# A change to a kernel

A Trainium2 kernel in Tile. Each change is traced through the code before it is run; then its result is given, and at the end why.

## The inputs

From the reference program:

~~~python
D_MODEL = 1024
BATCH = 1
SEQ = 2048
DEPTH = 1
GRID_W = 64
CTX_LEN = 256
D_MIX = D_MODEL
C_CONV = D_MIX // 2
CONV_K = 31
N_HEADS = 8
QK_NOPE = 64
QK_ROPE = 32
V_DIM = 64
Q_LORA = 384
KV_LORA = 256
D_FF = 2816
FFN_K = 3
Q_BLOCK = 128
ROPE_THETA = 10000.0
LN_EPS = 1e-5
ALPHA = (2 * DEPTH) ** 0.25
BETA = (8 * DEPTH) ** -0.25
D_IN = 2 * C_CONV + Q_LORA + KV_LORA + QK_ROPE
SOFTMAX_SCALE = (QK_NOPE + QK_ROPE) ** -0.5
kernel_name = 'hybrid_conformer_mla_convffn_prefix_ctx'
_drawn_inputs = setup_inputs
def setup_inputs(seed: int = 0) -> dict:
    key = jax.random.key(seed)
    ks = jax.random.split(key, 32)
    L = DEPTH
    def nrm(k, shape, s):
        return s * jax.random.normal(k, shape, jnp.float32)
    return {
        'x': nrm(ks[0], (BATCH, SEQ, D_MODEL), 1.0),
        'c': nrm(ks[1], (BATCH, D_MODEL), 1.0),
        'ctx': nrm(ks[2], (BATCH, CTX_LEN, D_MODEL), 1.0),
        'c_ctx': nrm(ks[3], (D_MODEL,), 1.0),
        'w_ada': nrm(ks[4], (L, D_MODEL, 6 * D_MODEL), D_MODEL ** -0.5),
        'b_ada': nrm(ks[5], (L, 6 * D_MODEL), 0.02),
        'w_in': nrm(ks[6], (L, D_MODEL, D_IN), D_MODEL ** -0.5),
        'conv_dw_w': nrm(ks[7], (L, CONV_K, C_CONV), CONV_K ** -0.5),
        'conv_dw_b': nrm(ks[8], (L, C_CONV), 0.02),
        'conv_ln_g': 1.0 + nrm(ks[9], (L, C_CONV), 0.05),
        'conv_ln_b': nrm(ks[10], (L, C_CONV), 0.02),
        'q_norm_g': 1.0 + nrm(ks[11], (L, Q_LORA), 0.05),
        'w_uq': nrm(ks[12], (L, Q_LORA, N_HEADS * (QK_NOPE + QK_ROPE)), Q_LORA ** -0.5),
        'kv_norm_g': 1.0 + nrm(ks[13], (L, KV_LORA), 0.05),
        'w_ukv': nrm(ks[14], (L, KV_LORA, N_HEADS * (QK_NOPE + V_DIM)), KV_LORA ** -0.5),
        'w_o': nrm(ks[15], (L, D_MIX, D_MODEL), BETA * D_MIX ** -0.5),
        'b_o': nrm(ks[16], (L, D_MODEL), 0.02),
        'ln1_g': 1.0 + nrm(ks[17], (L, D_MODEL), 0.05),
        'ln1_b': nrm(ks[18], (L, D_MODEL), 0.02),
        'w_up': nrm(ks[19], (L, D_MODEL, 2 * D_FF), D_MODEL ** -0.5),
        'ffn_dw_w': nrm(ks[20], (L, FFN_K, 2 * D_FF), FFN_K ** -0.5),
        'ffn_dw_b': nrm(ks[21], (L, 2 * D_FF), 0.02),
        'w_down': nrm(ks[22], (L, D_FF, D_MODEL), BETA * D_FF ** -0.5),
        'b_down': nrm(ks[23], (L, D_MODEL), 0.02),
        'ln2_g': 1.0 + nrm(ks[24], (L, D_MODEL), 0.05),
        'ln2_b': nrm(ks[25], (L, D_MODEL), 0.02),
    }
def setup_inputs(seed=0):
    import zlib
    import numpy as np
    out = dict(_drawn_inputs(seed))
    spreads = {}
    factors = {'ctx': 8.0,
     'c_ctx': 3.424,
     'b_ada': 3.515,
     'conv_dw_b': 8.0,
     'conv_ln_g': 7.313,
     'conv_ln_b': 37.085,
     'q_norm_g': 8.0,
     'w_uq': 3.331,
     'kv_norm_g': 8.0,
     'b_o': 5.384,
     'ln1_b': 2.825,
     'ffn_dw_b': 7.625,
     'b_down': 5.432,
     'ln2_b': 2.812}
    for name, (base, spread) in spreads.items():
        noise = np.random.default_rng([zlib.crc32(name.encode()), seed]).standard_normal(out[name].shape)
        drawn = base * np.exp(spread * noise) if base else spread * noise
        out[name] = __import__('jax').numpy.asarray(drawn.astype(out[name].dtype))
    for name, factor in factors.items():
        out[name] = (out[name] * factor).astype(out[name].dtype)
    return out
~~~

## The kernel

This version passes the check below. Parts that the changes do not touch are left out, as marked.

~~~python
import math
from contextlib import ExitStack
import numpy as np
import concourse.bass as bass
import concourse.tile as tile
from concourse import mybir
from concourse.masks import make_identity
from concourse._compat import with_exitstack
F32 = mybir.dt.float32
F32R = mybir.dt.float32r
F16 = mybir.dt.float16
AF = mybir.ActivationFunctionType
# ... lines 13 to 15 left out
DRAM = bass.MemoryType.DRAM
P = 128
D = 1024
KB = D // P
SEQ = 2048
NT = SEQ // P
# ... lines 22 to 29 left out
FF = 2816
NF = FF // P
NFH = NF // 2
EPS = 1e-5
ALPHA = 2.0 ** 0.25
SCALE = 96.0 ** -0.5
SHIFT = 14.0 * math.log(2.0)
HT = SEQ // 2
VH = 272
PC = (("", "", "", "ABC"),) * 4
DRS = ((4, 4, 3, 3), (4, 3, 3, 3), (0, 0, 0, 0))
DRQ = (7, 18)
P2D = (0, 1, 1)
PB = (2, 4, 3)
KN = (1152, 1664, 4)
LFB = 4
WQB = 9
# ... lines 47 to 53 stand in the diff
OPL = 1
WS0 = 2
OPV = (((0, 1, 2), (0, 1, 2)), ((), (0, 1, 2, 3)))
LNC = 9
MAN = ("PE", "Activation")
MANA = "all"
MANW = ("PE", "Activation")
MANU = ("DVE",)
MAND = ("SP", "Activation")
OI = (3, 12)
CTS = 4
CY = 2
W5C = 11
W5D = (2, 2, 2)
W5E = (1, 1, 2)
@with_exitstack
def layer(ctx, tc, t, out):
    nc = tc.nc
    V, S, G, T = nc.vector, nc.scalar, nc.gpsimd, nc.tensor
    dma = nc.sync.dma_start
    adma = nc.scalar.dma_start
    def pool(es, name, bufs=1, space=None, side=None):
# ... lines 76 to 81 left out
    def sub_lo(eng, lo, full, hi):
        eng.tensor_tensor(lo, full, hi.bitcast(F32), op=ALU.subtract)
    def mm3(ps, lh, ll, rh, rl, first, last):
        T.matmul(ps, lhsT=lh, rhs=rh, start=first, stop=False)
        T.matmul(ps, lhsT=lh, rhs=rl, start=False, stop=False)
        T.matmul(ps, lhsT=ll, rhs=rh, start=False, stop=last)
    const = pool(ctx, "const")
    dram = pool(ctx, "dram", space=DRAM)
# ... lines 90 to 92 left out
    G.memset(mhalf, -0.5)
    ones = const.tile([P, P], F32, name="ones")
    G.memset(ones, 1.0)
# ... lines 96 to 104 left out
    stats_m = const.tile([P, NT, 2], F32, name="stats_m")
    rv_c = const.tile([P, 4], F32, name="rv_c")
    sc_c = const.tile([P, 4], F32, name="sc_c")
    G_c = const.tile([P, KB], F32, name="G_c")
    B_c = const.tile([P, KB], F32, name="B_c")
    d_lat = dram.tile([6, P, NKEY], F32, name="d_lat")
    d_q = dram.tile([NH, P, SEQ], F32, name="d_q")
    d_k = dram.tile([4, P, NKEY], F32, name="d_k")
    d_conv = dram.tile([4, P, SEQ], F32, name="d_conv")
    d_h2 = dram.tile([KB, P, SEQ], F32, name="d_h2")
    d_r2 = dram.tile([SEQ, D], F32, name="d_r2")
    d_attn = dram.tile([SEQ, NH, 64], F32, name="d_attn")
    d_vv = dram.tile([NH, P, NKB, 130], F16, name="d_vv")
    d_vec = dram.tile([2, P, D], F32, name="d_vec")
    d_v = dram.tile([4, P, 2, HT], F32, name="d_v")
    d_act = dram.tile([NF, P, SEQ], F32, name="d_act")
    d_b = dram.tile([2, 4, 4, P, 512], F32, name="d_b")
# ... lines 122 to 127 stand in the diff
        G.tensor_tensor(r, r, mhalf[:, 0:n], op=ALU.pow)
        return r
    def bn(pl, src, nchunk, mv):
        st = pl.tile([P, nchunk, 6], F32, tag="bnst", name="bnst", bufs=4)
        w = 512
        for i in range(nchunk):
            V.bn_stats(st[:, i, :], src[:, i * w:(i + 1) * w])
        V.bn_aggr(mv, st)
    e1 = ExitStack()
    ps1 = pool(e1, "ps1", space=PSUM)
    def ptile(name):
        return ps1.tile([P, 512], F32, tag="a", name=name, bufs=8)
    s2 = const.tile([P, KB, 2], F32, name="s2")
    S.activation(s2, c_col, AF.Silu)
    rst = const.tile([P, NT + 2], F32, name="rst")
    conv_es = ExitStack()
# ... lines 144 to 155 left out
    def x_load(n):
        src = t["ctx"][(n - NT) * P:(n - NT + 1) * P, :] if n >= NT else t["x"][n * P:(n + 1) * P, :]
        xts[n] = p1b.tile([P, D], F32, tag="xt", name="xt", bufs=3)
        dma(xts[n], src)
    def x_stats(n):
        bn(p1, xts[n], 2, mvx[:, n, :])
        V.tensor_scalar(rst[:, n:n + 1], mvx[:, n, 1:2], EPS, None, op0=ALU.add)
        G.tensor_tensor(rst[:, n:n + 1], rst[:, n:n + 1], mhalf[:, 0:1], op=ALU.pow)
    def x_norm(n):
        V.tensor_scalar(xts[n], xts[n], mvx[:, n, 0:1], rst[:, n:n + 1], op0=ALU.subtract, op1=ALU.mult)
    tx = {}
    def t_x(n):
        tx[n] = [ptile("xtr"), ptile("xtr")]
        for k in range(KB):
            T.transpose(tx[n][k // 4][:, (k % 4) * P:(k % 4 + 1) * P], xts[n][:, k * P:(k + 1) * P], ident)
    man1 = ExitStack()
    def region(m):
# ... lines 173 to 175 left out
        elif m:
# ... lines 177 to 185 left out
    def split_x(n, hf=None):
        if hf != 1:
            xs[n] = [p1b.tile([P, KB, P], F32R, tag=nm, name=nm, bufs=2) for nm in ("xh", "xl")]
        sl = slice(0, KB) if hf is None else slice(4 * hf, 4 * hf + 4)
        V.tensor_copy(xs[n][0][:, sl], xf[n][:, sl])
        sub_lo(G, xs[n][1][:, sl], xf[n][:, sl], xs[n][0][:, sl])
# ... lines 192 to 197 left out
    def mod_rows(c0, ps):
        pt = ptile("padt")
        mrow = p1.tile([P, 6 * P], F32, tag="z", name="mrow", bufs=2)[0:2, 0:512]
        S.copy(mrow, ps[0:2, :])
        yield
        for i in range(4):
            T.transpose(pt[:, 2 * i:2 * i + 2], mrow[:, i * P:(i + 1) * P], ident[0:2, 0:2])
# ... lines 205 to 209 left out
    dacc = [cvp.tile([P, 772], F32, tag="cyy", name="dacc", bufs=4)[:, 0:512] for _ in range(2)]
    for ci, c0 in enumerate((0, D, 512)):
        ps = ptile("pada")
        for k in range(KB):
            w = t2k("wada")
            dma(w, t["w_ada"][k * P:(k + 1) * P, c0:c0 + 512])
            T.matmul(ps[0:2, :], lhsT=s2[:, k, :], rhs=w, start=(k == 0), stop=(k == KB - 1))
            if mr is not None and k == 1:
                next(mr)
# ... lines 219 to 223 left out
            if k % 3 == 2:
                kd = ci * 2 + k // 3
                if kd < KB:
                    w = cvp.tile([P, 512], F32, tag="chn", name="wadad", bufs=3)
                    dma(w, t["w_ada"][kd * P:(kd + 1) * P, 1536:2048])
                    for m in range(2):
                        if kd == 0:
                            V.tensor_scalar(dacc[m], w, s2[:, kd, m:m + 1], None, op0=ALU.mult)
                        else:
                            V.scalar_tensor_tensor(dacc[m], w, s2[:, kd, m:m + 1], dacc[m], op0=ALU.mult, op1=ALU.add)
        mr = mod_rows(c0, ps)
        next(mr)
# ... lines 236 to 240 left out
    for kd in range(6, KB):
        w = cvp.tile([P, 512], F32, tag="chn", name="wadad", bufs=3)
        dma(w, t["w_ada"][kd * P:(kd + 1) * P, 1536:2048])
        for m in range(2):
            V.scalar_tensor_tensor(dacc[m], w, s2[:, kd, m:m + 1], dacc[m], op0=ALU.mult, op1=ALU.add)
    t_x(order[1])
    pt = ptile("padt")
    for i in range(4):
        for m in range(2):
            T.matmul(pt[:, 2 * i + m:2 * i + m + 1], lhsT=dacc[m][:, i * P:(i + 1) * P], rhs=ones[:, 0:1], start=True, stop=True)
    next(mr)
# ... lines 252 to 255 left out
    win = {nm: ([], []) for nm, *_ in WIN}
    def w_in_ld():
        for nm, c0, w, pl, alt in WIN:
            for hk in range(2):
                rows = slice(hk * 512, (hk + 1) * 512)
                if alt == 0:
# ... lines 262 to 264 left out
                    sv = [sv[:, kk, :] for kk in range(4)]
                else:
                    sv = []
                    for kk in range(4):
                        stg = t2k("stg") if hk == 0 else cvp.tile([P, 772], F32, tag="cyy", name="stg", bufs=4)[:, 0:512]
                        k = hk * 4 + kk
                        dma(stg[:, :w], t["w_in"][k * P:(k + 1) * P, c0:c0 + w])
                        sv.append(stg[:, :w])
                yield
                for kk in range(4):
                    h = pl.tile([P, w], F32R, name=f"w{nm}h{hk * 4 + kk}")
                    l = pl.tile([P, w], F32R, name=f"w{nm}l{hk * 4 + kk}")
                    S.copy(h, sv[kk])
                    sub_lo(V, l, sv[kk], h)
                    win[nm][0].append(h)
                    win[nm][1].append(l)
    bg = []
    def drip(n):
        while n > 0 and bg:
            r = next(bg[0], None)
            if r is None:
                bg.pop(0)
# ... lines 287 to 291 left out
    def ada_ld(j):
        q, hk = divmod(j, 2)
# ... lines 294 to 297 left out
    def ada_bg():
        nxt = ada_ld(0)
        yield 1
        fin = None
        for q in range(8):
            acc = cvp.tile([P, 772], F32, tag="cyy", name="macc", bufs=4)[:, 0:512]
            for hk in range(2):
# ... lines 305 to 307 left out
                for kk in range(4):
                    k = hk * 4 + kk
                    if k == 0:
                        S.activation(acc, w[:, kk, :], AF.Copy, scale=s2[:, k, 0:1])
                    else:
                        V.scalar_tensor_tensor(acc, w[:, kk, :], s2[:, k, 0:1], acc, op0=ALU.mult, op1=ALU.add)
                    yield 1
                    if kk == 3 and fin is not None:
                        next(fin, None)
            fin = ada_fin(q, 2 * D + q * 512, acc)
        for _ in range(2):
            yield 1
            yield 1
            next(fin, None)
# ... lines 322 to 326 left out
    def ada_fin(q, c0, acc):
        i, c = divmod(q, 2)
        pg = ptile("pgb")
        if i in (0, 3):
            T.matmul(pg, lhsT=ones, rhs=acc, start=True, stop=True)
# ... lines 332 to 336 left out
        else:
            for kk in range(4):
                T.matmul(pg[:, kk:kk + 1], lhsT=acc[:, kk * P:(kk + 1) * P], rhs=ones[:, 0:1], start=True, stop=True)
# ... lines 340 to 343 left out
    def vnorm_bg():
# ... lines 345 to 347 left out
        for _ in range(4):
# ... lines 349 to 352 left out
        for _ in range(4):
            yield 1
        for j in range(4):
            for k in range(2):
                T.matmul(pn[:, j:j + 1], lhsT=w[:, k, j * P:(j + 1) * P], rhs=ones[:, 0:1], start=(k == 0), stop=(k == 1))
        yield 1
        V.tensor_scalar(sc_c, pn[:, 0:4], 2.0 ** -20, 1e-30, op0=ALU.mult, op1=ALU.max)
        G.tensor_tensor(sc_c, sc_c, mhalf[:, 0:4], op=ALU.pow)
# ... lines 361 to 367 left out
        for j in range(4):
            dg = w[:, j // 2, (j % 2) * P:(j % 2 + 1) * P]
            T.matmul(pb[:, j * P:(j + 1) * P], lhsT=ones, rhs=dg, start=True, stop=True)
        yield 1
        S.copy(vsc, pb)
# ... lines 373 to 375 left out
    def conv_load(g, cvp):
        v = cvp.tile([P, 4, 2, VH], F32, tag="v", name="v", bufs=2)
        lo = g * 256 - 8
        hi = lo + VH
        a, b = max(lo, 0), min(hi, HT)
        if a > lo:
            G.memset(v[:, :, :, 0:a - lo], 0.0)
        if b < hi:
            G.memset(v[:, :, :, VH - (hi - b):], 0.0)
        for e in range(2):
            dma(v[:, :, e, a - lo:b - lo], d_v[:, :, e, a:b].rearrange("j p n -> p j n"))
        return v
    def conv_tap(cvp, onp, acc, src, wt, n, bias=None):
        if n == 0:
            if onp:
                S.activation(acc, src, AF.Identity, scale=wt, bias=0.0 if bias is None else bias)
            elif bias is None:
                V.tensor_scalar(acc, src, wt, None, op0=ALU.mult)
            else:
                V.tensor_scalar(acc, src, wt, bias, op0=ALU.mult, op1=ALU.add)
        elif onp:
            tm = cvp.tile([P, 258], F32, tag="cts", name="cts", bufs=CTS)[:, 0:acc.shape[-1]]
            S.activation(tm, src, AF.Copy, scale=wt)
            G.tensor_tensor(acc, acc, tm, op=ALU.add)
        else:
            V.scalar_tensor_tensor(acc, src, wt, acc, op0=ALU.mult, op1=ALU.add)
    def conv_bg(groups, cvp, ptile, pc):
        vn = None
        for g in groups:
# ... lines 405 to 411 left out
            cy = [cvp.tile([P, 772], F32, tag="cyy", name="cyy", bufs=4) for _ in range(4)]
# ... lines 413 to 424 left out
            for st_ in range(3):
                for j in range(4):
                    onp = "C" in pc[g][j]
                    if st_ == 0 and onp:
                        G.tensor_tensor(ys[j][:, 1, 0:256], ys[j][:, 0, 1:257], bs[j], op=ALU.add)
                    elif st_ == 0:
                        V.scalar_tensor_tensor(ys[j][:, 1, 0:256], ys[j][:, 0, 1:257], conv2b[:, 1, j:j + 1], bs[j],
                                               op0=ALU.add, op1=ALU.add)
                    elif st_ == 1:
                        (G if onp else V).tensor_tensor(v[:, j, 0, 1:], v[:, j, 0, 1:], v[:, j, 1, 1:], op=ALU.add)
                    else:
                        (G if onp else V).tensor_tensor(ys[j][:, 0, 0:256], ys[j][:, 0, 0:256], bs[j], op=ALU.add)
                yield 1
            for k in range(16):
                for j in range(4):
                    onp = "C" in pc[g][j]
                    acc, src, wt = ys[j][:, 1, 0:256], v[:, j, 0, k + 1:k + 257], convs[:, j, k:k + 1]
# ... lines 442 to 483 left out
        ps = ptile(name)
# ... lines 485 to 497 left out
    def z_rope(n):
# ... lines 499 to 502 left out
        if n < NT:
            tmp = p1.tile([P, 4, 16], F32, tag="rt", name="rt", bufs=2)
            cs, sn = rot[:, n, 0, :], rot[:, n, 1, :]
# ... lines 506 to 527 left out
        o = p1.tile([P, 6, P], F32, tag="lo", name="lo", bufs=1)
# ... lines 529 to 550 left out
    for _ in range(3):
# ... lines 552 to 581 left out
    def w2_alloc():
        for nm, kk, w in (("k", 2, 512), ("v", 2, 512), ("q", 3, NH * P)):
            wkv[nm] = [p3w.tile([P, kk, w], F32R, name=f"w{nm}{hl}") for hl in "hl"]
    def wk_prep():
        wkh, wkl = wkv["k"]
        for kk in range(2):
# ... lines 588 to 610 left out
    for q in range(NTT):
# ... lines 612 to 620 left out
        if q == NTT - 1:
            for nm, src in (("k", "w_uk"), ("v", "w_uv")):
                raw[nm] = p1b.tile([P, D], F32, tag="xt", name="raw", bufs=3).rearrange("p (k n) -> p k n", k=2)
# ... lines 624 to 694 left out
    def k_load(kst, h, rope, cs, dma=dma):
# ... lines 696 to 702 left out
    def v_load(h, dma=dma):
# ... lines 704 to 706 left out
    def q_load(h, q4, dma=dma):
# ... lines 708 to 722 left out
        sub_lo(V if nsp in LSV else G, l[:, :W], f[:, :W], h[:, :W])
# ... lines 724 to 730 left out
    def slot(fn=None):
# ... lines 732 to 781 left out
    for kind, g in stages:
        off, W = span(g)
        ntile = W // P
        if kind == "kv":
# ... lines 786 to 804 left out
            for i in range(ntile):
# ... lines 806 to 809 left out
                def fin_v(i=i, pv=pv, vst=vst, off=off, ntile=ntile):
                    pvv = pv.rearrange("p (h d) -> p h d", h=NH)
                    S.copy(vst[:, :, i, 0:64], pvv)
                    V.tensor_tensor(vst[:, :, i, 65:129], pvv, vst[:, :, i, 0:64], op=ALU.subtract)
                    if i == ntile - 1:
                        pre.append(lambda: dma(d_vv[:, :, off // P:off // P + ntile, :].rearrange("h p n d -> p h (n d)"),
# ... lines 816 to 819 left out
        else:
            while nsp < nuse + 3:
                ahead()
            cq = [lats.pop((g, k)) for k in range(3)]
            if g == 3:
                for a in range(KC):
                    pre.append(lambda a=a: k_load(kst0, 0, False, k_cols(a)))
                    if a >= 1:
                        pre.append(lambda a=a: k_split(kst0, 0, k_half(0, False), k_cols(a - 1)))
            for h in range(NH):
# ... lines 830 to 832 left out
                def fin_q(h=h, pq=pq, g=g):
                    o = nqo.pop() if nqo else qo_t()
# ... lines 835 to 845 left out
                if g == 3 and pre:
                    pre.pop(0)()
# ... lines 848 to 854 left out
    while pre:
        pre.pop(0)()
# ... lines 857 to 875 left out
    at = pool(e4, "at", side="left")
# ... lines 877 to 881 left out
    def scores(u):
        h, qt = divmod(u, NT)
        e = h % 2
        qh, ql = qs_[u // 4]
        qs = slice((qt % 4) * P, (qt % 4 + 1) * P)
        mx = at.tile([P, NC_ + 2], F32, tag="mx", name="mx", bufs=3)
        sl = []
        for a, (c0, w) in enumerate(CHS):
            ps = pss.tile([P, 512], F32, tag="s", name="s", bufs=7)
            for n, (lq, ks) in enumerate(((qh, kth[e]), (qh, ktl[e]), (ql, kth[e]))):
                T.matmul(ps[:, :w], lhsT=lq[:, qs], rhs=ks[:, c0:c0 + w], start=(n == 0), stop=(n == 2))
            sl.append(ps[:, :w])
# ... lines 894 to 897 left out
    def exps(sl, mx):
        ph = at.tile([P, 2, NKEY], F16, tag="ph", name="ph", bufs=PB[1])
        p32 = at.tile([P, NKEY], F32, tag="p32", name="p32", bufs=PB[0])
        for a, (c0, w) in enumerate(CHS):
            S.activation(p32[:, c0:c0 + w], sl[a], AF.Exp, scale=SCALE, bias=mx[:, NC_ + 1:NC_ + 2])
        return ph, p32
    def his(ph, p32):
        S.copy(ph[:, 0, :HA], p32[:, :HA])
    def splits(ph, p32):
        V.tensor_copy(ph[:, 0, HA:], p32[:, HA:])
        V.tensor_tensor(ph[:, 1, LP:], p32[:, LP:], ph[:, 0, LP:], op=ALU.subtract)
        G.tensor_tensor(ph[:, 1, :LP], p32[:, :LP], ph[:, 0, :LP], op=ALU.subtract)
# ... lines 910 to 913 left out
    def values(u, pt):
        h, qt = divmod(u, NT)
        vh = vs_[h]
        po = o2[:, u % 2, :]
        for kb in range(NKB):
            T.matmul(po[:, 0:129], lhsT=pt[:, kb, :], rhs=vh[:, kb, 0:129], start=(kb == 0), stop=False)
            T.matmul(po[:, 0:65], lhsT=pt[:, NKB + kb, :], rhs=vh[:, kb, 0:65], start=False, stop=(kb == NKB - 1))
        return po
    def evac(u, po):
        if u % 4 == 0:
            obs[u // 4] = at1.tile([P, 4, 130], F32, tag="ob", name="ob", bufs=2)
        S.copy(obs[u // 4][:, u % 4, 0:129], po[:, 0:129])
    oh7 = wpa.tile([P, NT, 128], F32, name="oh7")
    def combine(u):
        h, qt = divmod(u, NT)
        ob = obs.pop(u // 4)
# ... lines 930 to 932 left out
        elif (u - 3) % (2 * NT) == 0:
# ... lines 934 to 937 left out
        G.tensor_tensor(ob[:, :, 0:64], ob[:, :, 0:64], ob[:, :, 65:129], op=ALU.add)
        G.tensor_tensor(oh[:, qt - 3:qt + 1, (h % 2) * 64:(h % 2 + 1) * 64], ob[:, :, 0:64], ri.to_broadcast([P, 4, 64]), op=ALU.mult)
# ... lines 940 to 947 left out
    def wo_split(k, c, pl, eng):
        w = wst.pop((k, c)) if k < 4 else wraw[k][:, c * 512:(c + 1) * 512]
        sl = slice(c * 512, (c + 1) * 512)
# ... lines 951 to 957 left out
        S.copy(woh[k][:, sl], w)
        sub_lo(eng, wol[k][:, sl], w, woh[k][:, sl])
    def conv_split(cf, ch, cl, eng):
        S.copy(ch, cf)
        sub_lo(eng, cl, cf, ch)
    ys = {}
    def y_conv(tt, ch, cl):
        ys[tt] = [psw.tile([P, 512], F32, tag="s", name="y", bufs=7) for _ in range(2)]
        for c in range(2):
            sl = slice(c * 512, (c + 1) * 512)
            for k in range(4):
                mm3(ys[tt][c], ch[:, k, :], cl[:, k, :], woh[k][:, sl], wol[k][:, sl], k == 0, False)
    def y_attn(tt, ah, al):
        for c in range(2):
            sl = slice(c * 512, (c + 1) * 512)
# ... lines 973 to 982 left out
    for u in range(NU + LAG + 1):
        h, qt = divmod(u, NT)
        if u < NU:
            if h + 1 < NH and qt == 1:
                kstn = k_tile()
                k_load(kstn, h + 1, False, slice(0, NKEY), adma)
                if h == 0:
                    k_load(kstn, 1, True, slice(0, NKEY), adma)
            if qt % 4 == 0 and u + 4 < NU:
                ql_ = q_load(*divmod(u // 4 + 1, 4), adma)
# ... lines 993 to 1010 left out
        if u - 1 in ex:
            pts[u - 1] = splits(*ex.pop(u - 1))
# ... lines 1013 to 1019 left out
        if u - NU in YC:
            tt = YC.index(u - NU)
            y_conv(tt, *early[tt])
        if w in pts:
            po = values(w, pts.pop(w))
        if w >= 1 and w % 4 == 0:
            combine(w - 1)
        if u < NU:
            ph, p32 = exps(*st.pop(u))
# ... lines 1029 to 1032 left out
            if h + 1 < NH and 3 <= qt < 3 + KC:
                k_split(kstn, h + 1, slice(0, P) if h == 0 else k_half(h + 1, False), k_cols(qt - 3))
            if qt % 4 == 1 and u + 4 < NU:
                qs_[u // 4 + 1] = q_split(ql_)
            if WU <= u < WU + 32 and u % 4 == 2:
                wo_split((u - WU) // 8, (u - WU) // 4 % 2, wpa, G)
            if u in (NU - 5, NU - 3, NU - 1):
# ... lines 1040 to 1047 left out
                conv_split(early[tt], eh, el, G)
                early[tt] = (eh, el)
        elif w < NU:
            evac(w, po)
            wo_split(4 + u - NU, 0, wpb, V)
            wo_split(4 + u - NU, 1, wpb, G)
# ... lines 1054 to 1068 left out
    def w5_x(tt):
        S.activation(xr[tt], xr[tt], AF.Identity, scale=stats_m[:, tt, 0:1], bias=stats_m[:, tt, 1:2])
        G.tensor_tensor(xr[tt], xr[tt], g1b, op=ALU.add)
    def w5_conv(tt):
        h = wpb.tile([P, 4, P], F32R, tag="ch", name="ch", bufs=2)
        l = wpb.tile([P, 4, P], F32R, tag="cl", name="cl", bufs=2)
        conv_split(cfs.pop(tt), h, l, G)
        chs[tt] = (h, l)
    def w5_atr(tt):
        p = pso.tile([P, 2, 256], F32, tag="o", name="otr", bufs=1)
        p = [p[:, c, :] for c in range(2)]
        for j in range(4):
            T.transpose(p[j // 2][:, (j % 2) * P:(j % 2 + 1) * P], ats[tt][:, j * P:(j + 1) * P] if j < 3 else oh7[:, tt, :], ident)
        return p
    def w5_at(tt, p):
        h = wpb.tile([P, 4, P], F32R, tag="ah", name="ah", bufs=2)
        l = wpb.tile([P, 4, P], F32R, tag="al", name="al", bufs=2)
        for c in range(2):
            pv = p[c].rearrange("p (j n) -> p j n", j=2)
            S.copy(h[:, 2 * c:2 * c + 2, :], pv)
            V.tensor_tensor(l[:, 2 * c:2 * c + 2, :], pv, h[:, 2 * c:2 * c + 2, :].bitcast(F32), op=ALU.subtract)
        ach[tt] = (h, l)
    def w5_res(tt):
# ... lines 1092 to 1094 left out
        for c in range(2):
            sl = slice(c * 512, (c + 1) * 512)
# ... lines 1097 to 1099 left out
        ys.pop(tt)
# ... lines 1101 to 1104 left out
    def w5_norm(tt):
        x = xr[tt]
        r, nb = nrm.pop(tt)
        S.activation(x, x, AF.Identity, scale=r, bias=nb)
        dma(d_r2[tt * P:(tt + 1) * P, :], x)
    def w5_htr(tt):
        ps = []
        for hf in range(2):
            p = psw.tile([P, 512], F32, tag="s", name="htr", bufs=7)
            for j in range(4):
                k = hf * 4 + j
                T.transpose(p[:, j * P:(j + 1) * P], xr[tt][:, k * P:(k + 1) * P], ident)
            ps.append(p)
        return ps
    def w5_h2(tt, ps):
        h2 = wpb.tile([P, KB, P], F32, tag="h2" if tt < NT - 1 else "x", name="h2", bufs=1 if tt < NT - 1 else 3)
        for k in range(KB):
            S.activation(h2[:, k, :], ps[k // 4][:, (k % 4) * P:(k % 4 + 1) * P], AF.Identity, scale=G_c[:, k:k + 1], bias=B_c[:, k:k + 1])
        dma(d_h2[:, :, tt * P:(tt + 1) * P].rearrange("k p n -> p k n"), h2)
# ... lines 1124 to 1130 stand in the diff
    def h_tile(i, nm):
        pl = fr if i < 2 else fh
        return (pl.tile([P, 4, HC], F32R, tag=f"hh{i}", name=nm + "h", bufs=1),
                pl.tile([P, 4, HC], F32R, tag=f"hl{i}", name=nm + "l", bufs=1))
    TOP = ("t2", "t3", "t1", "t4")
    def h_ld(half, kb, nb, kk):
        f = f_tile("fb")
        r0 = half * HT + nb * HC
        dma(f, d_h2[kb * 4 + kk, :, r0:r0 + HC])
        return f
    def put(half, o, kk, src, eng):
        hh, hl = hop[half, o]
        S.copy(hh[:, kk, :], src)
        sub_lo(eng, hl[:, kk, :], src, hh[:, kk, :])
    def t_bg(half, direct):
        for o in direct:
            hop[half, o] = h_tile(OPS.index(o), "o")
        for kk in range(4):
            b12, b22, b11, b21 = (h_ld(half, kb, nb, kk) for kb, nb in ((0, 1), (1, 1), (0, 0), (1, 0)))
            yield 1
            V.tensor_tensor(b22, b22, b12, op=ALU.subtract)
# ... lines 1152 to 1160 stand in the diff
                if TOP[n] not in direct:
                    dma(d_b[half, n, kk], f)
            yield 1
    def op_ld(half, o):
        fs = []
        for kk in range(4):
            if o in TOP:
                fs.append(f_tile("fb"))
                dma(fs[kk], d_b[half, TOP.index(o), kk])
            else:
                fs.append(h_ld(half, int(o[1]) - 1, int(o[2]) - 1, kk))
        return fs
    def op_put(half, o, fs):
        hop[half, o] = h_tile(OPS.index(o), "o")
# ... lines 1175 to 1189 stand in the diff
            V.tensor_tensor(r["s1"], r["a21"], r["a22"], op=ALU.add)
        elif j == 1:
            r["s2"] = w_tile("s2")
            V.tensor_tensor(r["s2"], r["s1"], r["a11"], op=ALU.subtract)
        elif j == 2:
            r["s3"] = w_tile("s3")
            V.tensor_tensor(r["s3"], r["a11"], r["a21"], op=ALU.subtract)
        elif j == 3:
            r["s4"] = w_tile("s4")
            V.tensor_tensor(r["s4"], r["a12"], r["s2"], op=ALU.subtract)
    def w_split(r, j):
        w = r[WOP[j]]
        h = fr.tile([P, 4, P], F32R, tag="wuh", name="wuh", bufs=RNG)
        l = fr.tile([P, 4, P], F32R, tag="wul", name="wul", bufs=RNG)
# ... lines 1204 to 1215 stand in the diff
        return fx.tile([P, HC], F32, tag=nm, name=nm, bufs=1)
    CW = (HT - 1, HT + 1)
    CO = (0, HT - 1)
    def conv_edge(half, blk, c):
        if half == 0:
            S.copy(cs[:, blk, :], c[:, HT:HT + 2])
        else:
            S.copy(c[:, 0:2], cs[:, blk, :])
    def conv3(half, blk, c, y):
        n, o = CW[half], 2 if half == 0 else 1
        S.activation(y[:, :n], c[:, o:o + n], AF.Identity, scale=fw[:, blk, 1:2], bias=fb[:, blk:blk + 1])
        a = 1 if half == 0 else 0
        V.scalar_tensor_tensor(y[:, a:n], c[:, o - 1 + a:o - 1 + n], fw[:, blk, 0:1], y[:, a:n], op0=ALU.mult, op1=ALU.add)
        z = n if half == 0 else n - 1
# ... lines 1230 to 1243 stand in the diff
        ps = psw.tile([P, 512], F32, tag="s", name="pr", bufs=7)
        prod(j, 0, wsp.pop((0, j)), ps)
        return ps
    bg.append(conv_bg((3,), c3p, lambda nm: psw.tile([P, 512], F32, tag="s", name=nm, bufs=7), PC))
    w5_ld(0)
    bos = [wpb.tile([P, 512], F32, tag="cf", name="bo", bufs=2) for _ in range(2)]
    for c in range(2):
        dma(bos[c], t["b_o"][c * 512:(c + 1) * 512].partition_broadcast(P))
    w5_ldx(0)
    w5_ld(1)
    for c in range(2):
        G.tensor_tensor(g1b[:, c * 512:(c + 1) * 512], g1b[:, c * 512:(c + 1) * 512], bos[c], op=ALU.mult)
    w5_at(0, w5_atr(0))
    w5_x(0)
    nc_ = 3
    for tt in range(NT + 1):
# ... lines 1260 to 1265 left out
        if tt == W5C + 1:
            bg.append(first_prep())
# ... lines 1268 to 1274 left out
        if 3 <= tt < NT:
            y_conv(tt, *chs.pop(tt))
# ... lines 1277 to 1280 left out
        if tt == NT:
            flush()
            p0 = prod_s(0)
            fe = [f_tile("fe") for _ in range(2)]
        if tt >= 1:
            w5_norm(tt - 1)
        if tt == NT:
            S.copy(fe[0], p0)
# ... lines 1289 to 1293 left out
        if tt < NT:
            y_attn(tt, *ach.pop(tt))
# ... lines 1296 to 1300 left out
        if tt == NT:
            p1 = prod_s(1)
            for j in range(WS0, RNG):
                wsp[0, j] = w_split(raws[0], j)
        if tt >= 1:
            w5_h2(tt - 1, hp_)
        if tt == NT:
            V.tensor_tensor(fe[1], p1, fe[0], op=ALU.add)
# ... lines 1309 to 1319 left out
    fx = pool(e7, "fx", side="left")
    cs = fx.tile([P, 2 * NF, 2], F32, name="cs")
    prs = [(half, f) for half in range(2) for f in range(NF)]
    NGR = 3
    NTH = NT // 2
    NGT = NPR * NTH * NGR
    gran = {}
    DWO = ("b11", "b21", "t2", "t3", "t1", "b22", "t4")
    def nblk(g):
        return min(4, NFH - g * 4)
    def g_ld(i):
        u, g = divmod(i, NGR)
        pr, tt = divmod(u, NTH)
        a = w_tile("act")
        k0, nb, t0 = g * 4, nblk(g), tt * P
        if pr < 2 or pr == 6:
            src = d_act[(pr > 0) * NFH + k0:(pr > 0) * NFH + k0 + nb, :, (pr == 6) * HT + t0:(pr == 6) * HT + t0 + P]
        else:
            src = d_s[(1, 2, 0, 3)[pr - 2], k0:k0 + nb, :, t0:t0 + P]
        dma(a[:, 0:nb, :], src.rearrange("f p n -> p f n"))
        gran[i] = a
    def g_split(i):
        nb = nblk(i % NGR)
        a = gran.pop(i)
        h = fr.tile([P, 4, P], F32R, tag="wuh", name="ah", bufs=RNG)
        l = fr.tile([P, 4, P], F32R, tag="wul", name="al", bufs=RNG)
        S.copy(h[:, 0:nb, :], a[:, 0:nb, :])
        sub_lo(G if i % 3 == 2 else V, l[:, 0:nb, :], a[:, 0:nb, :], h[:, 0:nb, :])
        gran[i] = (h, l)
    wdt, wdr = {}, {}
    def wd_ld(pr, g):
        wdr[pr, g] = []
        for f in range(g * 4, g * 4 + nblk(g)):
            w = f_tile("wd")[:, 0:512]
            dma(w, d_t[pr, f])
            wdr[pr, g].append(w)
    def wd_prep(pr, g):
        hh, hl = h_tile((pr * 3 + g) % 6, "wd")
        for kk, w in enumerate(wdr.pop((pr, g))):
            S.copy(hh[:, kk, :512], w)
            sub_lo(G if kk % 2 else V, hl[:, kk, :512], w, hh[:, kk, :512])
        wdt[pr, g] = (hh, hl)
    g2r = fx.tile([P, D], F32, name="g2r")
    def tw_bg():
        dma(g2r, d_vec[1])
        for f in range(NFH):
            b = {}
            for nm, kb, nb in (("b11", 0, 0), ("b12", 0, 1), ("b21", 1, 0), ("b22", 1, 1)):
                b[nm] = f_tile("tw")[:, 0:512]
                r0 = (kb * NFH + f) * P
                dma(b[nm], t["w_down"][r0:r0 + P, nb * 512:(nb + 1) * 512])
            yield 1
            for n, nm in enumerate(b):
                c = int(nm[2] == "2")
                V.tensor_tensor(b[nm], b[nm], g2r[:, c * 512:(c + 1) * 512], op=ALU.mult)
                if n % 2:
                    yield 1
            for nm in ("b11", "b21", "b22"):
                dma(d_t[DWO.index(nm), f], b[nm])
            yield 1
            for n, (o, x, y) in enumerate((("b11", "b12", "b11"), ("b12", "b22", "b12"), ("b22", "b22", "b11"), ("b21", "b22", "b21"))):
                V.tensor_tensor(b[o], b[x], b[y], op=ALU.subtract)
                if n % 2:
                    yield 1
# ... lines 1384 to 1431 stand in the diff
        ca = fx.tile([P, 2 + HT], F32, tag="ca", name="ca", bufs=1)
# ... lines 1433 to 1467 stand in the diff
                    wd_ld(0, j + 1)
# ... lines 1469 to 1510 stand in the diff
    e8 = ExitStack()
    fd = pool(e8, "fd", side="left")
    et = [fd.tile([P, 512], F32, name=f"et{i}") for i in range(NTH)]
    u3 = [fd.tile([P, 512], F32, name=f"u3{i}") for i in range(NTH)]
    std = fd.tile([P, NT, 2, 6], F32, name="std")
    rh = fh.tile([P, 4 * HC], F32, tag="hh6", name="rh", bufs=1)
    rl = fh.tile([P, 4 * HC], F32, tag="hl6", name="rl", bufs=1)
    ag, ab, l2g, l2b = rh[:, 0:D], rh[:, D:2 * D], rl[:, 0:D], rl[:, D:2 * D]
    def d_rows():
        dma(ag, t["ln1_g_row"].partition_broadcast(P))
        dma(ab, t["ln1_b_row"].partition_broadcast(P))
        V.tensor_scalar(ag, ag, ALPHA, None, op0=ALU.mult)
        yield
        for c in range(2):
            cs = slice(c * 512, (c + 1) * 512)
            bd, g2 = f_tile("bd")[:, 0:512], f_tile("g2")[:, 0:512]
            dma(bd, t["b_down"][cs].partition_broadcast(P))
            dma(g2, d_vec[1, :, cs])
            G.tensor_tensor(bd, bd, g2, op=ALU.mult)
            V.scalar_tensor_tensor(ab[:, cs], ab[:, cs], ALPHA, bd, op0=ALU.mult, op1=ALU.add)
# ... lines 1531 to 1534 left out
    def res_ld(row, c):
# ... lines 1536 to 1538 left out
        G.tensor_tensor(r, r, ab[:, c * 512:(c + 1) * 512], op=ALU.add)
# ... lines 1540 to 1544 left out
    def d_ln(row, h0, h1, late):
# ... lines 1546 to 1550 left out
        for c, h in ((0, h0), (1, h1)):
            cs = slice(c * 512, (c + 1) * 512)
            S.activation(h, h, AF.Identity, scale=r, bias=nb)
            V.tensor_tensor(h, h, l2g[:, cs], op=ALU.mult)
            (V if late or c else G).tensor_tensor(h, h, l2b[:, cs], op=ALU.add)
            dma(out[row * P:(row + 1) * P, cs], h)
    def d_pre(pr, tt):
        if pr == 1:
            pre_[pr, tt] = res_ld(tt, 0)
        elif pr == 4:
            pre_[pr, tt] = (res_ld(NTH + tt, 1), res_ld(tt, 1))
        elif pr == 5:
            pre_[pr, tt] = (y_ld(tt), res_ld(NTH + tt, 0))
        elif pr == 6:
            pre_[pr, tt] = y_ld(NTH + tt)
    def d_fin(pr, tt, ps):
        x = pre_.pop((pr, tt), None)
        if pr == 0:
            S.copy(et[tt], ps)
        elif pr == 1:
# ... lines 1571 to 1574 left out
        elif pr == 2:
            V.tensor_tensor(et[tt], ps, et[tt], op=ALU.add)
        elif pr == 3:
            V.tensor_tensor(u3[tt], ps, et[tt], op=ALU.add)
        elif pr == 4:
            row = NTH + tt
            V.tensor_tensor(x[0], x[0], u3[tt], op=ALU.add)
# ... lines 1582 to 1586 left out
        elif pr == 5:
# ... lines 1588 to 1590 left out
            V.tensor_tensor(u3[tt], u3[tt], x[1], op=ALU.add)
        else:
            row = NTH + tt
            V.tensor_tensor(u3[tt], u3[tt], ps, op=ALU.subtract)
            V.bn_stats(std[:, row, 0, :], u3[tt])
            d_ln(row, u3[tt], x, tt == NTH - 1)
    dr_ = d_rows()
    pend = None
    for u in range(NPR * NTH):
        pr, tt = divmod(u, NTH)
        ps = cps("down")
        for g in range(NGR):
            i = u * NGR + g
            nb = nblk(g)
            ah, al = gran.pop(i)
            hh, hl = wdt[pr, g]
            for kk in range(nb):
                mm3(ps, ah[:, kk, :], al[:, kk, :], hh[:, kk, :512], hl[:, kk, :512], g == 0 and kk == 0, g == NGR - 1 and kk == nb - 1)
            if i + RNG < NGT:
                g_split(i + RNG)
            if i + GLA < NGT:
                g_ld(i + GLA)
# ... lines 1613 to 1615 left out
            if g == 2:
                if u + 1 < NPR * NTH:
                    d_pre(*divmod(u + 1, NTH))
                if pr == 0 and tt in (1, 3):
                    next(dr_)
                if pr + 1 < NPR and tt in (0, 2, 4):
                    wd_ld(pr + 1, tt // 2)
                if pr + 1 < NPR and tt in (1, 3, 5):
# ... lines 1624 to 1630 left out
def _cols(a, n):
    return np.ascontiguousarray(np.reshape(a, (n, P)).T)
def _tables():
# ... lines 1634 to 1638 left out
    cs, sn = np.cos(ang), np.sin(ang)
    rot = np.stack([cs, sn], axis=1).reshape(NT, P, 2, 16).transpose(1, 0, 2, 3)
    one = np.ones((64, SEQ), np.float32)
    rope = np.concatenate([cs.T, cs.T, sn.T, sn.T], axis=0)
    qtab = np.stack([np.concatenate([one, rope]), np.concatenate([rope, one])])
    return np.ascontiguousarray(rot, dtype=np.float32), np.ascontiguousarray(qtab, dtype=np.float32)
def arrays_of(inputs):
# ... lines 1646 to 1674 left out
    a["w_up"] = f["w_up"][0].reshape(KB, P, 2 * NF, P).transpose(2, 1, 0, 3)
    a["ffn_w"] = f["ffn_dw_w"][0].reshape(3, 2 * NF, P).transpose(2, 1, 0)
    a["ffn_b"] = _cols(f["ffn_dw_b"], 2 * NF)
# ... lines 1678 to 1695 left out
~~~

## The check

Each version is built for the chip and then run in the instruction-level simulator with its race detector on. The run must end, and the outputs must be finite and agree with the reference within bounds. A version can fail by a data race, a semaphore race, a deadlock, NaN or inf, wrong values, a read of memory that it has not written, or a refusal by the build. The simulator fills memory that was never written with NaN and refuses most reads of bytes that still belong to an earlier tile. Tile gives a tile its slot at its first write; tiles of one tag take their slots in the order in which the code first writes them, while other ready work may be reordered; a deadlock over slots is found when the kernel is built.

## Change 1, to the kernel above

~~~diff
--- before.py
+++ after.py
@@ -47,7 +47,9 @@
 RNG = 6
 FRB = 6
 GLA = 10
-TWS = (0, 0, 1, 0, 1, 1, 2)
+TWS = (0, 1, 0, 1, 1, 0, 2)
+FSL = (0, 2, 3, 5)
+SSL = (1, 2, 4, 5)
 WVV = (0, 1)
 LSV = (0, 1)
 YC = (0, 2, 4)
@@ -122,6 +124,7 @@
     d_res = dram.tile([SEQ, 512], F32, name="d_res")
     d_s = dram.tile([4, NFH, P, HT], F32, name="d_s")
     d_t = dram.tile([7, NFH, P, 512], F32, name="d_t")
+    d_ws = dram.tile([NF, 4, P, 4, P], F32, name="d_ws")
     def rstd_of(pl, var_ap, n=1):
         r = pl.tile([P, n], F32, tag="rstd", name="rstd", bufs=6)
         V.tensor_scalar(r, var_ap, EPS, None, op0=ALU.add)
@@ -1124,7 +1127,7 @@
         xr.pop(tt)
     HC = HT // 2
     NPR = 7
-    OPS = ("b11", "t2", "b21", "t3", "t1", "t4", "b22")
+    OPS = ("b11", "b21", "t2", "t1", "t3", "b22", "t4")
     hop = {}
     def f_tile(nm):
         return fr.tile([P, HC], F32, tag="f", name=nm, bufs=FRB)
@@ -1152,9 +1155,9 @@
             V.tensor_tensor(b12, b12, b11, op=ALU.subtract)
             if "b11" in direct:
                 put(half, "b11", kk, b11, G)
+            if "b21" in direct:
+                put(half, "b21", kk, b21, V)
             V.tensor_tensor(b11, b22, b11, op=ALU.add)
-            if "t2" in direct:
-                put(half, "t2", kk, b11, V)
             V.tensor_tensor(b21, b21, b11, op=ALU.subtract)
             yield 1
             for n, f in enumerate((b11, b22, b12, b21)):
@@ -1175,15 +1178,23 @@
         for kk in range(4):
             put(half, o, kk, fs[kk], (V if kk in OPV[half][o in TOP] else G))
     raws, wsp = {}, {}
-    WOP = ("a11", "s2", "a12", "s3", "s1", "a22", "s4")
+    WOP = ("a11", "a12", "s2", "s1", "s3", "s4", "a22")
     def w_tile(nm):
         return fr.tile([P, 4, P], F32, tag="wq", name=nm, bufs=WQB)
-    def w_ld(f):
+    RAW = {"a11": (0, 0), "a21": (1, 0), "a22": (1, 1), "a12": (0, 1)}
+    SUM = ("s1", "s2", "s3", "s4")
+    def w_ld(f, nms=("a11", "a21", "a12", "a22")):
         r = {}
-        for nm, blk, kb in (("a11", f, 0), ("a21", NF + f, 0), ("a22", NF + f, 1), ("a12", f, 1)):
+        for nm in nms:
             r[nm] = w_tile(nm)
-            dma(r[nm], t["w_up"][blk, :, kb * 4:kb * 4 + 4, :])
+            if nm in RAW:
+                blk, kb = RAW[nm]
+                dma(r[nm], t["w_up"][blk * NF + f, :, kb * 4:kb * 4 + 4, :])
+            else:
+                dma(r[nm], d_ws[f, SUM.index(nm)])
         return r
+    def s_put(f, r, j):
+        dma(d_ws[f, j], r[SUM[j]])
     def w_sum(r, j):
         if j == 0:
             r["s1"] = w_tile("s1")
@@ -1204,12 +1215,13 @@
         S.copy(h, w)
         sub_lo(G, l, w, h)
         return h, l
-    def prod(j, half, wp_, ps):
+    def prod(j, half, wp_, ps, fresh=True):
         wh, wl = wp_
         hh, hl = hop[half, OPS[j]]
         for k in range(4):
             for n, (lw, rx) in enumerate(((wh, hh), (wh, hl), (wl, hh))):
-                T.matmul(ps, lhsT=lw[:, k, :], rhs=rx[:, k, :], start=(k == 0 and n == 0), stop=(k == 3 and n == 2))
+                T.matmul(ps, lhsT=lw[:, k, :], rhs=rx[:, k, :], start=(fresh and k == 0 and n == 0), stop=(k == 3 and n == 2),
+                         skip_group_check=not fresh)
     def cps(nm):
         return ps6.tile([P, HC], F32, tag="c", name=nm, bufs=8)
     def eu(nm):
@@ -1230,14 +1242,15 @@
         V.scalar_tensor_tensor(y[:, :z], c[:, o + 1:o + 1 + z], fw[:, blk, 2:3], y[:, :z], op0=ALU.mult, op1=ALU.add)
     def first_prep():
         raws[0] = w_ld(0)
-        for _ in t_bg(0, ("b11", "t2")):
+        for _ in t_bg(0, ("b11", "b21")):
             yield 1
         for j in range(4):
             w_sum(raws[0], j)
+            s_put(0, raws[0], j)
         for j in range(WS0):
             wsp[0, j] = w_split(raws[0], j)
             yield 1
-        pre_b.append(op_ld(0, "b21"))
+        pre_b.append(op_ld(0, OPS[2]))
         yield 1
     pre_b = []
     def prod_s(j):
@@ -1384,48 +1397,82 @@
             for nm, src in (("t1", "b11"), ("t3", "b12"), ("t2", "b22"), ("t4", "b21")):
                 dma(d_t[DWO.index(nm), f], b[src])
             yield 1
-    def s_bg(f, ya):
+    def s_ld(f):
         b = []
         lo = f < NFH
         for c in range(2):
-            cs = slice(c * 512, (c + 1) * 512)
-            cb = slice(HT + c * 512, HT + (c + 1) * 512)
+            cs_ = slice(c * 512, (c + 1) * 512)
+            cb_ = slice(HT + c * 512, HT + (c + 1) * 512)
             b.append([])
-            for src in (() if lo else (d_act[f - NFH, :, cb], d_act[f - NFH, :, cs])):
+            for src in (() if lo else (d_act[f - NFH, :, cb_], d_act[f - NFH, :, cs_])):
                 b[c].append(f_tile("sa"))
                 dma(b[c][-1], src)
             w = 512 - c
             b[c].append(f_tile("sa"))
             dma(b[c][-1][:, :w], d_act[f, :, c * 512:c * 512 + w])
-            if c:
-                S.copy(b[c][-1][:, w:], ya[:, 0:1])
-        yield
-        for c in range(2):
-            x = b[c]
-            y = ya[:, 1 + c * 512:1 + (c + 1) * 512]
-            if lo:
-                G.tensor_tensor(x[0], x[0], y, op=ALU.subtract)
-            else:
-                V.tensor_tensor(x[0], x[0], y, op=ALU.add)
-                V.tensor_tensor(x[1], x[0], x[1], op=ALU.subtract)
-                V.tensor_tensor(x[2], x[2], x[1], op=ALU.subtract)
-            yield
-        for c in range(2):
-            cs = slice(c * 512, (c + 1) * 512)
-            for k, x in zip((2,) if lo else (0, 1, 3), b[c]):
-                dma(d_s[k, f % NFH, :, cs], x)
-        yield
+        return b
+    def s_sum(f, ya, b, c):
+        x = b[c]
+        y = ya[:, 1 + c * 512:1 + (c + 1) * 512]
+        if c:
+            S.copy(x[-1][:, 511:512], ya[:, 0:1])
+        if f < NFH:
+            G.tensor_tensor(x[0], x[0], y, op=ALU.subtract)
+        else:
+            V.tensor_tensor(x[0], x[0], y, op=ALU.add)
+            V.tensor_tensor(x[1], x[0], x[1], op=ALU.subtract)
+            V.tensor_tensor(x[2], x[2], x[1], op=ALU.subtract)
+    def s_st(f, b, c):
+        for k, x in zip((2,) if f < NFH else (0, 1, 3), b[c]):
+            dma(d_s[k, f % NFH, :, c * 512:(c + 1) * 512], x)
     LU = len(prs) * NPR
-    op_put(0, "b21", pre_b[0])
-    tail = []
+    op_put(0, OPS[2], pre_b[0])
+    sched = {}
+    def at_slot(i, fn):
+        sched.setdefault(i, []).append(fn)
+    def slot_ld(m):
+        if m >= LU:
+            g_ld(m - LU)
+        elif m >= NF * NPR:
+            p, j = divmod(m, NPR)
+            raws.setdefault(p, {}).update(w_ld(prs[p][1], (WOP[j],)))
+    def fin(p, half, f, ca, cb):
+        yt = {}
+        n = CW[half]
+        i0 = (p + 1) * NPR
+        def f0():
+            yt["b"] = fx.tile([P, HT + 1], F32, tag="yb", name="yb", bufs=1)
+            conv_edge(half, NF + f, cb)
+            conv3(half, NF + f, cb, yt["b"])
+        def f1():
+            yt["a"] = fx.tile([P, HT + 1], F32, tag="ya", name="ya", bufs=2)
+            conv_edge(half, f, ca)
+            conv3(half, f, ca, yt["a"])
+        def f2():
+            S.activation(yt["a"][:, :n], yt["a"][:, :n], AF.Silu)
+        def f3():
+            y = yt["a"][:, :n]
+            V.tensor_tensor(y, y, yt["b"][:, :n], op=ALU.mult)
+            dma(d_act[f, :, CO[half]:CO[half] + n], y)
+        def f4():
+            yt["s"] = s_ld(f)
+        for k, fn in zip(FSL, (f1, f0, f2, f3)):
+            at_slot(i0 + k, fn)
+        if half == 1:
+            at_slot(i0 + 3, f4)
+            for c in range(2):
+                at_slot(i0 + 6 + c, lambda c=c: s_sum(f, yt["a"], yt["s"], c))
+                at_slot(i0 + 8 + c, lambda c=c: s_st(f, yt["s"], c))
     for p, (half, f) in enumerate(prs):
         last = p + 1 == len(prs)
-        if not last:
+        if p + 1 < NF:
             raws[p + 1] = w_ld(prs[p + 1][1])
-        else:
+            for k, i in enumerate(SSL):
+                i = p * NPR + max(i, 2 if p == 0 else 0)
+                at_slot(i, lambda p=p, k=k: w_sum(raws[p + 1], k))
+                at_slot(i + 2, lambda p=p, k=k: s_put(p + 1, raws[p + 1], k))
+        if last:
             wd_ld(0, 0)
-            for i in range(3):
-                g_ld(i)
         if p == 1:
             twg = tw_bg()
             tbg = t_bg(1, ())
@@ -1433,35 +1480,45 @@
         cb = fx.tile([P, 2 + HT], F32, tag="cb", name="cb", bufs=1)
         (ca0, ca1), (cb0, cb1) = ((c[:, 2:2 + HC], c[:, 2 + HC:]) for c in (ca, cb))
         e1t, u2, u3, u4 = eu("e1"), eu("u2"), eu("u3"), eu("u4")
-        adds = ((None, None), (u2, e1t), (ca0, e1t), (u3, u2), (cb1, u3), (cb0, u3), (ca1, u4))
-        todo_ = tail
-        tail = []
         if p == 0:
-            for x, y in zip((e1t, u2), fe):
-                S.copy(x, y)
-            op_put(0, "t3", op_ld(0, "t3"))
+            S.copy(e1t, fe[0])
+            S.copy(ca0, fe[1])
+            op_put(0, OPS[3], op_ld(0, OPS[3]))
         for j in range(2 if p == 0 else 0, NPR):
-            ps = cps("prod")
-            prod(j, half, wsp.pop((p, j)), ps)
-            if j == 0:
-                S.copy(e1t, ps)
+            i = p * NPR + j
+            if j == (2 if p == 0 else 0):
+                px = cps("px")
+                prod(j, half, wsp.pop((p, j)), px)
+            elif j % 2 == 0:
+                prod(j, half, wsp.pop((p, j)), px, False)
             else:
-                V.tensor_tensor(adds[j][0], ps, adds[j][1], op=ALU.add)
-            if j == 4:
-                V.tensor_tensor(u4, ps, u2, op=ALU.add)
-            if todo_:
-                todo_.pop(0)()
-            if not last and j < 4:
-                for k in range(0 if p == 0 and j == 2 else j, j + 1):
-                    w_sum(raws[p + 1], k)
-            i = p * NPR + j + RNG
+                pz = cps("prod")
+                prod(j, half, wsp.pop((p, j)), pz)
+            if j % 2 == 0:
+                to = (e1t, u2, u3, cb0)[j // 2]
+                if p == 0:
+                    V.tensor_tensor(to, px, e1t, op=ALU.add)
+                else:
+                    S.copy(to, px)
+            if j == 1:
+                V.tensor_tensor(ca0, pz, e1t, op=ALU.add)
+            elif j == 3:
+                V.tensor_tensor(u4, pz, u2, op=ALU.add)
+                p3_ = pz
+            elif j == 4:
+                V.tensor_tensor(cb1, p3_, u3, op=ALU.add)
+            elif j == 5:
+                V.tensor_tensor(ca1, pz, u4, op=ALU.add)
             if p == 0 and j == 2:
                 wsp[0, 6] = w_split(raws[0], 6)
                 wsp[1, 0] = w_split(raws[1], 0)
-            if i < LU:
-                wsp[divmod(i, NPR)] = w_split(raws[i // NPR], i % NPR)
+            for fn in sched.pop(i, ()):
+                fn()
+            if i + RNG < LU:
+                q, k = divmod(i + RNG, NPR)
+                wsp[q, k] = w_split(raws[q], k)
             else:
-                g_split(i - LU)
+                g_split(i + RNG - LU)
             if last and j < 3:
                 wd_prep(0, j)
                 if j < 2:
@@ -1469,42 +1526,17 @@
             for _ in range(TWS[j] if 1 <= p < NF - 1 else 0):
                 if next(twg, None) is None:
                     next(tbg, None)
-            if last:
-                g_ld(j + 3)
+            slot_ld(i + GLA)
             if p == 0 and 2 <= j < 5:
                 op_put(0, OPS[j + 2], op_ld(0, OPS[j + 2]))
             if p in (NF - 1, NF) and 0 <= (p - NF + 1) * NPR + j - OPL < NPR:
                 o = OPS[(p - NF + 1) * NPR + j - OPL]
                 op_put(1, o, op_ld(1, o))
         raws.pop(p)
-        def fin(half=half, f=f, ca=ca, cb=cb):
-            yt = {}
-            def f0():
-                yt["b"] = fx.tile([P, HT + 1], F32, tag="yb", name="yb", bufs=1)
-                conv_edge(half, NF + f, cb)
-                conv3(half, NF + f, cb, yt["b"])
-            def f1():
-                yt["a"] = fx.tile([P, HT + 1], F32, tag="ya", name="ya", bufs=2)
-                conv_edge(half, f, ca)
-                conv3(half, f, ca, yt["a"])
-            def f2():
-                y = yt["a"][:, :CW[half]]
-                S.activation(y, y, AF.Silu)
-            def f3():
-                n = CW[half]
-                y = yt["a"][:, :n]
-                V.tensor_tensor(y, y, yt["b"][:, :n], op=ALU.mult)
-                dma(d_act[f, :, CO[half]:CO[half] + n], y)
-                if half == 1:
-                    yt["s"] = s_bg(f, yt["a"])
-                    next(yt["s"])
-            def f4():
-                if half == 1:
-                    next(yt["s"], None)
-            return [f0, f1, f2, f3, f4, f4, f4]
-        tail = fin()
-    for fn in tail:
-        fn()
+        fin(p, half, f, ca, cb)
+    for i in sorted(sched):
+        for fn in sched[i]:
+            fn()
     e7.close()
     if MAND != MANU:
         region(MAND)
~~~

### Trace

1. The diff in order.
   - Constants: `TWS` reordered, `FSL` and `SSL` new.
   - DRAM tile `d_ws` [22,4,128,4,128] added.
   - `OPS` and `WOP` permuted; `t_bg` puts b21 directly instead of t2.
   - `w_ld` takes names and can read sums from `d_ws`; `s_put` writes them (tag "wq", 9 slots).
   - `prod` gains `fresh`, so one PSUM tile `px` (tag "c", 8 banks) takes several products.
   - `first_prep` stores sums and preloads `OPS[2]`.
   - `s_bg` is split into `s_ld`/`s_sum`/`s_st` (tag "f", 6 slots).
   - A `sched` table replaces `tail` and `todo_`; `slot_ld` loads 10 slots ahead.

2. Do `OPS` and `WOP` still pair alike? Old pairs: (a11,b11) (s2,t2) (a12,b21) (s3,t3) (s1,t1) (a22,t4) (s4,b22). New: (a11,b11) (a12,b21) (s2,t2) (s1,t1) (s3,t3) (s4,b22) (a22,t4). The set is the same.

3. Are the sums right, p>0? Old: u2=P(s2t2)+e1, ca0=P(a12b21)+e1, u3=P(s3t3)+u2, cb1=P(s1t1)+u3, u4=P(s1t1)+u2, cb0=P(a22t4)+u3, ca1=P(s4b22)+u4. New: j=0 copies px to e1t; j=1 gives ca0; j=2 px=P0+P(s2t2), copied to u2; j=3 u4=pz+u2, pz kept as `p3_`; j=4 px adds s3t3, so u3, then cb1=`p3_`+u3; j=5 ca1; j=6 px adds a22t4, so cb0. All equal.

4. p=0 starts at j=2 with a fresh px lacking P0. There `V.tensor_tensor(to, px, e1t, op=ALU.add)` adds e1t=fe[0]=P0 at j=2, 4, 6. `fe[1]` is now P(a12b21)+P0, which is ca0, and the code copies it there. Right.

5. Does the reopened px accumulate properly? At j=0 k=0 n=0 `start` is set; later products have `start=False`. The Trainium skill's PSUM page says a matmul without first_mm adds where the bit is set, that `last_mm` does not change this, and that ScalarE and VectorE accesses leave the bits alone. px fills 512 fp32, one whole bank, so no other group's start can clear it. The S.copy read at j=0 and the matmul write at j=2 are ordered by the tile's access history. `skip_group_check=not fresh` covers the group check. Live banks: px, `p3_`, one or two pz, under 8. Each add has a single PSUM operand.

6. `t_bg`: is b21 still raw at its put? Before it, only b22 and b12 are changed; b21 changes after `b11 = b22 + b11`. Raw. t2 is no longer in `direct`, so `d_b[half, 0, kk]` is written before `op_ld(0, OPS[2])` reads it. Indices 0 and 1 still live in `fr`. Remaining p=0 loads: OPS[3] before the loop, OPS[4..6] at j=2..4, each ahead of its product.

7. Sum timing. For p+1, sums come at slots 1,2,4,5 of p; (p+1,j) splits at slot j+1: s2 (made 2) at 3, s1 (made 1) at 4, s3 (made 4) at 5, s4 (made 5) at 6. `sched` runs before the split. At p=0, `max(i, 2)` places s1 and s2 both at slot 2 in order; s_puts at 4,4,6,7. The put at slot 7 reads `raws[1]`, popped only after p=1. Sound.

8. Could "wq" run out of 9 slots? Deaths: a11, a21, s1 at slot 4; a12, s2 at 5; s3 at 6; s4, a22 at 7. The next four loads precede slot 7 with two older tiles alive: six. Within a p at most eight live. Transition: i=144 loads (22,0) while a12,a22,s2,s3 remain; at 145, at most seven. Second half: loaded at i+10, split at i+6, about five. No cycle.

9. Who writes `d_ws` first? f=0 in `first_prep`; f=1..21 during p=0..20, last put at slot 147. First second-half sum read is (22,2)=156 at i=146, f=0. Row 21 is read far later. Every m from 154 is loaded, since i=144 starts it, and split at i=148. `RAW` maps a21 to NF+f, kb 0 and a12 to f, kb 1, as before.

10. Handover to down: g_ld(0) at i=298, g_ld(9) at 307; the down loop begins at i+10. g_split(0..5) runs at 302..307. These granules cover columns 0..511, written in half 0.

11. `fin` buffers. ca(p) is read at (p+1) slot 0, ca(p+1) first written at j=1. cb(p) is read at slot 2, cb(p+1) written at j=4. yb lives slots 2 to 5, one buffer. ya lives from 0 to 7 in half 1, two buffers; at 301 s_sum of p=41 and ya of p=42 coexist, two. Fits.

12. `s_ld` precedes the d_act write of f3: does it read unwritten bytes? It reads row f up to column 1022 (w=511 for c=1), the half 0 range 0..1022; f3 writes from 1023. Column 511 of the c=1 tile comes from ya[:,0:1] in `s_sum`, after the product of slot 5. Rows f-11 were finished eleven p earlier. Covered.

13. Tag "f": s_ld takes 6 slots at slot 3 and frees them by slot 9, that is slot 2 of the next p; the next load is at 3. At the end, s_ld(41) at 297 holds all six while wd_ld(0,0) is coded before 301, and the stores come at 302 and 303. Does this lock? Those stores need only tiles already holding slots and ya(41); nothing they need waits on wd tiles. The scheduler may issue them first. Then wd 4+4+3 are consumed by wd_prep, whose products do not need "f". s_ld(42) at 304 follows. No cycle.

14. Leftovers 308..317 run sorted: store of 42 at 310 before load of 43 at 311, all before `e7.close()`. `d_s` is complete before the down loop's pr 2 loads.

15. Ring "wuh": at i=2 after product 2, outstanding j=3,4,5, then (0,6),(1,0),(1,1): six of six. `TWS` still sums to 5.

16. The riskiest new access is the repeated accumulation into px after a read; it closes by the whole-bank tile and `start` only on the first product. Next is the "f" overlap at 301, closed by the independence of the stores. No fault was found, so a pass is the forecast.

Verdict before the run: it passes the check (chance of passing: 85 in 100).

### Result

The version passed the check. It also gave the right result on a Trainium2 chip.

## Why change 1 passed

A near version deadlocked:

~~~text
DeadlockException: Deadlock detected!
Tile ca_18947 (needed by I-18990, InstTensorTensor from kernel.py::1504) is waiting for a slot of tag 'ca' (without tag= or offset=, a tile's tag is its name) of pool 'fx' (bufs=1); all of that tag's slots are held by ca_18751.
Tile tw_19253 (needed by I-19254, InstDMACopy from kernel.py::1383) is waiting for a slot of tag 'f' of pool 'fr' (bufs=6); all of that tag's slots are held by tw_18998, tw_19000, tw_19002, tw_19004, tw_19249, tw_19251.
[cut]
~~~

From that version to this one:

~~~diff
--- before.py
+++ after.py
@@ -49,5 +49,5 @@
 GLA = 10
 TWS = (0, 1, 0, 1, 1, 0, 2)
-FSL = (0, 2, 4, 5)
+FSL = (0, 2, 3, 5)
 SSL = (1, 2, 4, 5)
 WVV = (0, 1)
@@ -1457,5 +1457,5 @@
         def f4():
             yt["s"] = s_ld(f)
-        for k, fn in zip(FSL, (f0, f1, f2, f3)):
+        for k, fn in zip(FSL, (f1, f0, f2, f3)):
             at_slot(i0 + k, fn)
         if half == 1:
~~~

The tightest place is the single slot of tag `ca` (`bufs=1`). Tile p's `ca` is still read by its own `conv_edge` and `conv3` in `f1`, which runs in the next product group. That group writes its new `ca` at j = 1 with `V.tensor_tensor(ca0, pz, e1t, op=ALU.add)`.

`zip(FSL, (f1, f0, f2, f3))` with `FSL = (0, 2, 3, 5)` puts `f1` at slot 0, so every read of the old `ca` is coded before that write. `f0` then sits at slot 2, and `cb`'s first new write is at j = 4.

The near version differs only in these lines. Its `(f0, f1, f2, f3)` puts `f1` at slot 2, after the write at j = 1. Its message names exactly this: ca_18947, needed by InstTensorTensor I-18990, waits for tag 'ca' while ca_18751 holds the only slot. Counting lines from the hunk headers, the blamed line is the `ca0` add.

The rule comes from the check's text and the message: a slot is given at first write, and the old tile must be released first. The tag 'f' wait of tw_19253 is likely a consequence. The printed part of the message does not say why the scheduler did not move `f1` ahead of the write.

Repeated accumulation into `px` holds because one tile fills a whole bank and only the first product sets `start`.

The trace in hindsight. Step 11 decided it: "ca(p) is read at (p+1) slot 0, ca(p+1) first written at j=1". The near version breaks precisely that order, and step 11 also places `cb`'s read at slot 2 before its write at j = 4.

The result settles step 13's doubt about tag "f" at slot 301 (the stores at 302 and 303 are coded after `wd_ld(0, 0)`), which rested on the scheduler issuing the stores first. It also settles step 5's guess that `skip_group_check=not fresh` satisfies the group check. The chip run separately supports reading `px` between its products.

To carry over. When deferred work is moved between slots, check for each single-buffer tag that the last read of the old tile is coded before the first write of the next one.
